# Reordering of the seven Winograd products in the FFN down projection, with matching changes to operand preparation, accumulation and output evacuation

A Trainium2 kernel in Tile, reviewed for correctness before it was run.

## The reference

~~~python
import math
import jax, jax.numpy as jnp
from jax import lax
import numpy as np
D_MODEL = 1024
BATCH = 1
SEQ = 1024
DEPTH = 1
ATTN_HEADS = 8
ATTN_KV_HEADS = 2
ATTN_HEAD_DIM = 64
ATTN_GROUP = ATTN_HEADS // ATTN_KV_HEADS
WINDOW = 128
ATTN_BLOCK = WINDOW
ATTN_Q_WIDTH = ATTN_HEADS * ATTN_HEAD_DIM
ATTN_KV_WIDTH = ATTN_KV_HEADS * ATTN_HEAD_DIM
MLSTM_HEADS = 4
MLSTM_QK_DIM = 64
MLSTM_V_DIM = 128
MLSTM_QK_WIDTH = MLSTM_HEADS * MLSTM_QK_DIM
MLSTM_V_WIDTH = MLSTM_HEADS * MLSTM_V_DIM
MLSTM_CHUNK = 128
CONV_WIDTH = 4
D_FF = -(-(8 * D_MODEL) // (3 * 256)) * 256
NORM_EPS = 1e-6
SPLIT_SIZES = (ATTN_Q_WIDTH, ATTN_KV_WIDTH, ATTN_KV_WIDTH,
               2 * MLSTM_QK_WIDTH, MLSTM_V_WIDTH,
               MLSTM_V_WIDTH, MLSTM_HEADS, MLSTM_HEADS,
               D_MODEL, D_MODEL)
IN_WIDTH = sum(SPLIT_SIZES)
kernel_name = "hybrid_swa_sink_alibi_mlstm_gated_swiglu"
def _split_points():
    pts, acc = [], 0
    for s in SPLIT_SIZES[:-1]:
        acc += s
        pts.append(acc)
    return pts
def rmsnorm(x, g):
    x32 = x.astype(jnp.float32)
    y = x32 * lax.rsqrt(jnp.mean(x32 * x32, axis=-1, keepdims=True) + NORM_EPS)
    return (y * g.astype(jnp.float32)).astype(x.dtype)
def alibi_slopes(n_heads):
    return jnp.exp2(-8.0 * jnp.arange(1, n_heads + 1, dtype=jnp.float32) / n_heads)
def sliding_window_attention(q, k, v, sinks):
    B, S, _ = q.shape
    W = ATTN_BLOCK
    nb = S // W
    qb = q.reshape(B, nb, W, ATTN_KV_HEADS, ATTN_GROUP, ATTN_HEAD_DIM)
    kb = k.reshape(B, nb, W, ATTN_KV_HEADS, ATTN_HEAD_DIM)
    vb = v.reshape(B, nb, W, ATTN_KV_HEADS, ATTN_HEAD_DIM)
    def with_prev(t):
        prev = jnp.pad(t, ((0, 0), (1, 0), (0, 0), (0, 0), (0, 0)))[:, :-1]
        return jnp.concatenate([prev, t], axis=2)
    kk, vv = with_prev(kb), with_prev(vb)
    s = jnp.einsum('bnqhgd,bnkhd->bhgnqk', qb, kk, preferred_element_type=jnp.float32)
    s = s * (ATTN_HEAD_DIM ** -0.5)
    qi = jnp.arange(W)[:, None]
    kj = jnp.arange(2 * W)[None, :]
    dist = qi - kj + W
    blk = jnp.arange(nb)[:, None, None]
    valid = (dist >= 0) & (dist < WINDOW) & ((blk > 0) | (kj >= W))
    slopes = alibi_slopes(ATTN_HEADS).reshape(ATTN_KV_HEADS, ATTN_GROUP)
    s = s - slopes[:, :, None, None, None] * dist.astype(jnp.float32)
    s = jnp.where(valid, s, -jnp.inf)
    sink = sinks.astype(jnp.float32).reshape(ATTN_KV_HEADS, ATTN_GROUP)[:, :, None, None, None]
    mx = jnp.maximum(jnp.max(s, axis=-1, keepdims=True), sink)
    p = jnp.exp(s - mx)
    p = p / (jnp.sum(p, axis=-1, keepdims=True) + jnp.exp(sink - mx))
    o = jnp.einsum('bhgnqk,bnkhd->bnqhgd', p.astype(v.dtype), vv)
    return o.reshape(B, S, ATTN_Q_WIDTH)
def causal_conv(x, w, b):
    S = x.shape[1]
    xp = jnp.pad(x, ((0, 0), (CONV_WIDTH - 1, 0), (0, 0)))
    out = xp[:, 0:S] * w[0]
    for j in range(1, CONV_WIDTH):
        out = out + xp[:, j:j + S] * w[j]
    return out + b
def mlstm_chunkwise(q, k, v, i_pre, f_pre):
    B, S, H, dk = q.shape
    dv = v.shape[-1]
    L = MLSTM_CHUNK
    nc = S // L
    def chunks(t):
        return t.astype(jnp.float32).reshape(B, nc, L, H, -1).transpose(1, 0, 3, 2, 4)
    def gchunks(t):
        return t.astype(jnp.float32).reshape(B, nc, L, H).transpose(1, 0, 3, 2)
    qs = chunks(q)
    ks = chunks(k) * (dk ** -0.5)
    vs = chunks(v)
    igs = gchunks(i_pre)
    lfs = gchunks(jax.nn.log_sigmoid(f_pre.astype(jnp.float32)))
    causal = jnp.tril(jnp.ones((L, L), dtype=bool))
    def step(carry, xs):
        C, n, m = carry
        qc, kc, vc, ic, lfc = xs
        b = jnp.cumsum(lfc, axis=-1)
        dlog = b[..., :, None] - b[..., None, :] + ic[..., None, :]
        dlog = jnp.where(causal, dlog, -jnp.inf)
        a = b + m[..., None]
        m_t = jnp.maximum(a, jnp.max(dlog, axis=-1))
        w_intra = jnp.exp(dlog - m_t[..., None])
        w_inter = jnp.exp(a - m_t)
        sc = jnp.einsum('bhtd,bhsd->bhts', qc, kc) * w_intra
        num = jnp.einsum('bhts,bhsv->bhtv', sc, vc) + w_inter[..., None] * jnp.einsum('bhtk,bhkv->bhtv', qc, C)
        nq = jnp.sum(sc, axis=-1) + w_inter * jnp.einsum('bhtk,bhk->bht', qc, n)
        h = num / jnp.maximum(jnp.abs(nq), jnp.exp(-m_t))[..., None]
        m_new = m_t[..., -1]
        w_state = jnp.exp(b[..., -1:] - b + ic - m_new[..., None])
        decay = jnp.exp(b[..., -1] + m - m_new)
        C_new = decay[..., None, None] * C + jnp.einsum('bhs,bhsk,bhsv->bhkv', w_state, kc, vc)
        n_new = decay[..., None] * n + jnp.einsum('bhs,bhsk->bhk', w_state, kc)
        return (C_new, n_new, m_new), h
    init = (jnp.zeros((B, H, dk, dv), jnp.float32),
            jnp.zeros((B, H, dk), jnp.float32),
            jnp.zeros((B, H), jnp.float32))
    _, hs = lax.scan(step, init, (qs, ks, vs, igs, lfs))
    return hs.transpose(1, 0, 3, 2, 4).reshape(B, S, H, dv)
def hybrid_layer(x, norm1_g, w_in, conv_w, conv_b, i_bias, f_bias, mlstm_norm_g, attn_sinks,
                 w_attn_branch, w_mlstm_branch, w_out, norm2_g, w_ffn_gate, w_ffn_up, w_ffn_down):
    B, S, _ = x.shape
    u = rmsnorm(x, norm1_g)
    proj = u @ w_in
    aq, ak, av, mqk, mv, mo, mi, mf, ga, gm = jnp.split(proj, _split_points(), axis=-1)
    ya = sliding_window_attention(aq, ak, av, attn_sinks) @ w_attn_branch
    qk = jax.nn.silu(causal_conv(mqk, conv_w, conv_b))
    mq, mk = jnp.split(qk, 2, axis=-1)
    h = mlstm_chunkwise(mq.reshape(B, S, MLSTM_HEADS, MLSTM_QK_DIM),
                        mk.reshape(B, S, MLSTM_HEADS, MLSTM_QK_DIM),
                        mv.reshape(B, S, MLSTM_HEADS, MLSTM_V_DIM),
                        mi + i_bias, mf + f_bias)
    h = rmsnorm(h, mlstm_norm_g.reshape(MLSTM_HEADS, MLSTM_V_DIM)).astype(x.dtype)
    h = h.reshape(B, S, MLSTM_V_WIDTH) * jax.nn.sigmoid(mo)
    ym = h @ w_mlstm_branch
    x = x + (jax.nn.sigmoid(ga) * ya + jax.nn.sigmoid(gm) * ym) @ w_out
    f = rmsnorm(x, norm2_g)
    x = x + (jax.nn.silu(f @ w_ffn_gate) * (f @ w_ffn_up)) @ w_ffn_down
    return x
def setup_inputs(seed: int = 0) -> dict:
    key = jax.random.key(seed)
    ks = jax.random.split(key, 20)
    f32 = jnp.float32
    def nrm(k, shape, scale):
        return jax.random.normal(k, shape, f32) * scale
    return {
        "x": nrm(ks[0], (BATCH, SEQ, D_MODEL), 1.0),
        "norm1_g": 1.0 + nrm(ks[1], (DEPTH, D_MODEL), 0.02),
        "w_in": nrm(ks[2], (DEPTH, D_MODEL, IN_WIDTH), D_MODEL ** -0.5),
        "conv_w": nrm(ks[3], (DEPTH, CONV_WIDTH, 2 * MLSTM_QK_WIDTH), CONV_WIDTH ** -0.5),
        "conv_b": nrm(ks[4], (DEPTH, 2 * MLSTM_QK_WIDTH), 0.01),
        "i_bias": nrm(ks[5], (DEPTH, MLSTM_HEADS), 0.1),
        "f_bias": jnp.linspace(3.0, 6.0, MLSTM_HEADS, dtype=f32)[None, :] + nrm(ks[6], (DEPTH, MLSTM_HEADS), 0.1),
        "mlstm_norm_g": 1.0 + nrm(ks[7], (DEPTH, MLSTM_V_WIDTH), 0.02),
        "attn_sinks": nrm(ks[8], (DEPTH, ATTN_HEADS), 0.5),
        "w_attn_branch": nrm(ks[9], (DEPTH, ATTN_Q_WIDTH, D_MODEL), ATTN_Q_WIDTH ** -0.5),
        "w_mlstm_branch": nrm(ks[10], (DEPTH, MLSTM_V_WIDTH, D_MODEL), MLSTM_V_WIDTH ** -0.5),
        "w_out": nrm(ks[11], (DEPTH, D_MODEL, D_MODEL), D_MODEL ** -0.5),
        "norm2_g": 1.0 + nrm(ks[12], (DEPTH, D_MODEL), 0.02),
        "w_ffn_gate": nrm(ks[13], (DEPTH, D_MODEL, D_FF), D_MODEL ** -0.5),
        "w_ffn_up": nrm(ks[14], (DEPTH, D_MODEL, D_FF), D_MODEL ** -0.5),
        "w_ffn_down": nrm(ks[15], (DEPTH, D_FF, D_MODEL), D_FF ** -0.5),
        "final_norm_g": 1.0 + nrm(ks[16], (D_MODEL,), 0.02),
    }
def reference(x, norm1_g, w_in, conv_w, conv_b, i_bias, f_bias, mlstm_norm_g, attn_sinks,
              w_attn_branch, w_mlstm_branch, w_out, norm2_g, w_ffn_gate, w_ffn_up, w_ffn_down,
              final_norm_g):
    for l in range(DEPTH):
        x = hybrid_layer(x, norm1_g[l], w_in[l], conv_w[l], conv_b[l], i_bias[l], f_bias[l],
                         mlstm_norm_g[l], attn_sinks[l], w_attn_branch[l], w_mlstm_branch[l],
                         w_out[l], norm2_g[l], w_ffn_gate[l], w_ffn_up[l], w_ffn_down[l])
    return rmsnorm(x, final_norm_g)
_drawn_inputs = setup_inputs
def setup_inputs(seed=0):
    import zlib
    import numpy as np
    out = dict(_drawn_inputs(seed))
    spreads = {}
    factors = {'norm1_g': 3.939,
     'conv_b': 30.729,
     'i_bias': 64.0,
     'mlstm_norm_g': 8.0,
     'attn_sinks': 32.361,
     'norm2_g': 4.062,
     'final_norm_g': 8.167}
    for name, (base, spread) in spreads.items():
        noise = np.random.default_rng([zlib.crc32(name.encode()), seed]).standard_normal(out[name].shape)
        drawn = base * np.exp(spread * noise) if base else spread * noise
        out[name] = __import__('jax').numpy.asarray(drawn.astype(out[name].dtype))
    for name, factor in factors.items():
        out[name] = (out[name] * factor).astype(out[name].dtype)
    return out
~~~

## The kernel before

This version passed the check below.

Parts that the change does not touch are left out, as marked.

~~~python
from contextlib import ExitStack
import numpy as np
import concourse.bass as bass
import concourse.tile as tile
from concourse import mybir
from concourse._compat import with_exitstack
F32 = mybir.dt.float32
F32R = mybir.dt.float32r
AF = mybir.ActivationFunctionType
ALU = mybir.AluOpType
PSUM = bass.MemoryType.PSUM
P = 128
S = 1024
D = 1024
FF = 2816
KD = D // P
NF = FF // P
NT = S // P
HALF = 512
EPS = 1e-6
BIG = 3.0e38
BF16 = mybir.dt.bfloat16
C_G1, C_G2, C_G3, C_GM, C_CW, C_CB, C_SINK, C_IB, C_FB, C_SEL, C_HM, C_END = 0, 8, 16, 24, 28, 44, 48, 56, 57, 58, 66, 70
@with_exitstack
def hybrid_block(ctx, tc, xT, xt, par, g3row, cst, abias, w_fm, w_mv, w_br, w_pr, w_dn, out):
    nc = tc.nc
    V, A, G, T = nc.vector, nc.scalar, nc.gpsimd, nc.tensor
    NB, NX = 37, 1032
    cp = ctx.enter_context(tc.tile_pool(name="cp", bufs=1))
    sb = ctx.enter_context(tc.tile_pool(name="sb", bufs=1))
    wp = ctx.enter_context(tc.tile_pool(name="wp", bufs=1))
    wk = ctx.enter_context(tc.tile_pool(name="wk", bufs=3))
    sm = ctx.enter_context(tc.tile_pool(name="sm", bufs=2))
    dr = ctx.enter_context(tc.tile_pool(name="dr", bufs=1, space=bass.MemoryType.DRAM))
    pm = ctx.enter_context(tc.tile_pool(name="pm", bufs=3, space=PSUM))
    ph_a = ExitStack()
    pa = ph_a.enter_context(tc.tile_pool(name="pa", bufs=2, space=PSUM))
    ph_0 = ExitStack()
    p0 = ph_0.enter_context(tc.tile_pool(name="p0", bufs=6))
    def blk(name, dtype=F32, n=1024):
        return sb.tile([P, n], dtype, name=name, tag="blk", bufs=NB)
    def work(name, dtype=F32):
        return wk.tile([P, HALF], dtype, name=name, tag="wk", bufs=3)
    def mm_ps():
        return pm.tile([P, HALF], F32, name="mm", tag="mm", bufs=3)
    def sc_ps():
        return pa.tile([P, HALF], F32, name="sc", tag="sc", bufs=2)
    def tp_ps():
        return pa.tile([P, HALF], F32, name="tp", tag="tp", bufs=2)
    def po_ps():
        return pa.tile([P, HALF], F32, name="po", tag="po", bufs=1)
    lo_eng = [V]
    def split(hi, lo, src, eng=V):
        A.activation(hi, src, AF.Copy)
        eng.tensor_tensor(lo, src, hi.bitcast(F32), ALU.subtract)
    def weights(src, nk, w=P):
        return weights_split(weights_load(src, nk * w), nk, w)
    def weights_load(src, n):
        raw = wp.tile([P, n], F32, name="wraw", tag="wraw", bufs=2)
        nc.sync.dma_start(out=raw, in_=src)
        return raw
    def weights_split(raw, nk, w=P, parts_at=None):
# ... lines 63 to 65 left out
        def part(c):
            hi = wp.tile([P, per * w], F32R, name="whi", tag="whi", bufs=5)
            lo = wp.tile([P, per * w], F32R, name="wlo", tag="wlo", bufs=5)
# ... lines 69 to 77 left out
    def product(ps, terms, between=None):
        n = len(terms)
        for i, (ah, al, bh, bl) in enumerate(terms):
            T.matmul(ps, ah, bh, start=(i == 0), stop=False)
            T.matmul(ps, ah, bl, start=False, stop=False)
            T.matmul(ps, al, bh, start=False, stop=(i == n - 1))
            if i == 1 and between:
                between()
    def hs(h):
# ... lines 87 to 93 left out
    prm = cp.tile([P, C_END], F32, name="prm")
    nc.sync.dma_start(out=prm, in_=par)
    ones = cp.tile([P, P], F32, name="ones")
    V.memset(ones, 1.0)
    nhalf = cp.tile([P, 8], F32, name="nhalf")
    V.memset(nhalf, -0.5)
    idn = cp.tile([P, P], F32, name="idn")
    msk = cp.tile([P, P], F32, name="msk")
    selr = cp.tile([64, 8], F32R, name="selr")
    nsink = cp.tile([P, 8], F32, name="nsink")
    Rt = cp.tile([P, S], F32, name="Rt")
    rstd1 = cp.tile([P, NT], F32, name="rstd1")
    def rstd_of(dst, ss, n, nt):
        V.tensor_scalar(dst[:, :nt], ss, 1.0 / n, EPS, ALU.mult, ALU.add)
        G.tensor_tensor(dst[:, :nt], dst[:, :nt], nhalf[:, :nt], ALU.pow)
    def rows_of(dst, rs, c0, ps):
        for t in range(4):
            T.matmul(ps[:, t * P:(t + 1) * P], rs[:, c0 + t:c0 + t + 1].to_broadcast([P, P]), idn, start=True, stop=True)
        A.activation(dst, ps, AF.Copy)
    ones_r = cp.tile([P, P], F32R, name="ones_r")
    A.activation(ones_r, ones, AF.Copy)
    warm = po_ps()
    for _ in range(6):
        T.matmul(warm, ones_r, ones_r[:, 0:1].to_broadcast([P, HALF]), start=True, stop=True)
    u, wq = [], [None] * 4
    xrs = [p0.tile([P, S], F32, name="xr", tag="x", bufs=6) for k in range(4)]
    wr = [wp.tile([P, 1024], F32, name="wraw", tag="wraw", bufs=2) for i in range(2)]
# ... lines 121 to 136 left out
    for k in range(KD):
# ... lines 138 to 140 left out
        for h, c in enumerate((hs(0), hs(1)) if k < 2 else (slice(0, S),)):
            A.activation(h_[:, c], xr[:, c], AF.Copy, scale=g)
            V.scalar_tensor_tensor(l_[:, c], xr[:, c], g, h_[:, c].bitcast(F32), ALU.mult, ALU.subtract)
            if k == 0:
# ... lines 145 to 148 left out
        if k + 4 < KD:
            xr = p0.tile([P, S], F32, name="xr", tag="x", bufs=6)
# ... lines 151 to 156 left out
    ss1 = sm.tile([P, 8], F32, name="ss1", bufs=1)
    for t in range(NT):
        x_ = p0.tile([P, S], F32, name="xt", tag="x", bufs=6)
# ... lines 160 to 162 left out
        else:
            V.tensor_tensor_reduce(x_, x_, x_, 1.0, 0.0, ALU.mult, ALU.add, ss1[:, t:t + 1])
    rstd_of(rstd1, ss1, D, NT)
    u_ = lambda k, h: (u[k][0][:, hs(h)], u[k][1][:, hs(h)])
# ... lines 167 to 171 left out
    for i in range(4):
        wt = wq[i] or weights(w_fm[i], KD)
        for h in range(2):
            if i == 3 and h == 1:
                continue
            qps.append(proj(wt, u_, KD, h, banks[2 * i + h]()))
# ... lines 178 to 188 left out
    for h in range(2):
# ... lines 190 to 192 left out
        for g in range(2):
            rows, rest = slice(g * 64, g * 64 + 64), slice(64 - g * 64, 128 - g * 64)
            kh, kl = khl[g][0][:, hs(h)], khl[g][1][:, hs(h)]
            A.activation(kh[rows], kf[rows], AF.Copy)
            A.activation(kh[rest], kf[rows], AF.Copy)
            V.tensor_tensor(kl[rows], kf[rows], kh[rows].bitcast(F32), ALU.subtract)
            V.tensor_copy(kl[rest], kl[rows].bitcast(F32))
# ... lines 200 to 202 left out
    for h in range(2):
        ps = proj(wt, u_, KD, h)
        A.activation(vT[:, hs(h)], ps, AF.Copy)
    def v_tokens(h):
        pt = tp_ps()
# ... lines 208 to 211 left out
        for t in range(4):
            i = h * 4 + t
            A.activation(vf[:, t * P:(t + 1) * P], pt[:, t * P:(t + 1) * P], AF.Copy, scale=rstd1[:, i:i + 1])
        v_ = blk("vhl", F32R).rearrange("p (a b d) -> p a b d", a=8, b=2)
        vf = vf.rearrange("p (a d) -> p a d", a=8)
# ... lines 217 to 219 left out
    ab = sb.tile([P, 2048], BF16, name="ab", tag="blk", bufs=NB)
# ... lines 221 to 224 left out
    pA = ph_a1.enter_context(tc.tile_pool(name="pA", bufs=2))
    o = [[None, None], [None, None]]
    st_a = {}
    def attn_a(n, g):
# ... lines 229 to 232 left out
        sv = pA.tile([P, 4, 256], F32, name="s", bufs=2)
        mx = sm.tile([P, 4], F32, name="mx")
        qs = pA.tile([P, 4, P], F32R, name="qs", bufs=2)
        for p in range(2):
            src, d = pv2(qT[half][p])[rows, :, pos:pos + P], slice(2 * p, 2 * p + 2)
            A.activation(qs[rows, d], src, AF.Copy)
            G.tensor_tensor(qs[rest, d], src, qs[rows, d].bitcast(F32), ALU.subtract)
        for p in range(2):
# ... lines 241 to 246 left out
            for i in range(2):
                hh = 2 * p + i
                V.tensor_tensor_reduce(sv[:, hh, c0:256], pv[:, i, c0:256], abv[:, g, hh, c0:256], 1.0, -BIG,
                                       ALU.add, ALU.max, mx[:, hh:hh + 1])
        sk = slice(g * 4, g * 4 + 4)
        nm = sm.tile([P, 4], F32, name="nm")
        V.scalar_tensor_tensor(nm, mx, -1.0, nsink[:, sk], ALU.mult, ALU.min)
        es = sm.tile([P, 4], F32, name="es")
        V.tensor_tensor(es, nm, nsink[:, sk], ALU.subtract)
        den = sm.tile([P, 4], F32, name="den")
# ... lines 257 to 259 left out
        A.activation(es, es, AF.Exp)
        V.tensor_tensor(den, den, es, ALU.add)
        V.reciprocal(den, den)
        for hh in range(4):
            G.tensor_scalar(sv[:, hh, c0:256], sv[:, hh, c0:256], den[:, hh:hh + 1], 1.0, ALU.mult, ALU.mult)
        st_a[n, g] = sv
    def attn_b(n, g):
# ... lines 267 to 269 left out
        sv = st_a.pop((n, g))
        if g == 0 and n % 4 == 0:
            for p in range(2):
                o[half][p] = blk("o")
        pts = {}
        for kb in range(k0, 2):
# ... lines 276 to 278 left out
            hi = pA.tile([P, HALF], F32R, name="pth", bufs=3)
            lo = pA.tile([P, HALF], F32R, name="ptl", bufs=3)
# ... lines 281 to 283 left out
    def attn_c(n, g):
# ... lines 285 to 289 left out
        for kb in range(k0, 2):
            i = n - 1 + kb
            for e in range(2):
                T.matmul(po, vhl[i // 4][:, (i % 4) * 2 + g], pts[kb][e], start=(kb == k0 and e == 0), stop=(kb == 1 and e == 1))
        ot = pA.tile([64, HALF], F32, name="ot", bufs=1)
        A.activation(ot, po[64:128], AF.Copy)
        for p in range(2):
            V.tensor_tensor(pv2(o[half][p])[rows, :, pos:pos + P], pv2(po[0:64, p * 256:(p + 1) * 256]),
                            pv2(ot[:, p * 256:(p + 1) * 256]), ALU.add)
    qk = [[None, None], [None, None]]
    def conv_items():
        for i in range(4):
            wt = weights(w_fm[6 + i], KD)
            cr = blk("cr")
            for h in range(2):
# ... lines 305 to 312 left out
                for j in range(2, -1, -1):
                    lag = 3 - j
                    z0 = lag if h == 0 else 0
                    dst = acc if j else res
                    if j == 0 and z0:
                        V.tensor_copy(res[:, 0:z0], acc[:, 0:z0])
                    V.scalar_tensor_tensor(dst[:, z0:], cr[:, h * HALF + z0 - lag:(h + 1) * HALF - lag], cw(j),
                                           acc[:, z0:], ALU.mult, ALU.add)
                yield
    gt = cp.tile([P, 64], F32, name="gt")
    vbv = []
    def mv_items():
        for grp in range(2):
# ... lines 326 to 328 left out
            for t in range(NT):
                if grp == 0 and t % 2 == 0:
                    vbv.append(blk("vb", F32, NX).rearrange("p (c h v) -> p c h v", c=2, h=4))
                ps = mm_ps()
# ... lines 333 to 338 left out
                vd = vbv[t // 2][:, t % 2, grp * 2:grp * 2 + 2]
                A.activation(vd[:, :, 0:128], pv2(ps[:, 0:256]), AF.Copy, scale=rstd1[:, t:t + 1])
                V.tensor_scalar(vd[:, :, 128], ps[:, 0:2], 1.0, 1.0, ALU.max, ALU.min)
                V.tensor_scalar(gt[:, grp * 32 + t * 4:grp * 32 + t * 4 + 4], ps[:, 256:260], rstd1[:, t:t + 1], None, ALU.mult)
# ... lines 343 to 356 left out
    gad = dr.tile([KD, P, S], F32, name="gad")
    gmd = dr.tile([KD, P, S], F32, name="gmd")
    od = dr.tile([2, 2, P, S], F32, name="od")
# ... lines 360 to 385 left out
    nmub = cp.tile([64, HALF], F32R, name="nmub")
    nmu = cp.tile([32, P], F32, name="nmu")
    gtok = cp.tile([P, 160], F32, name="gtok")
    def gates():
# ... lines 390 to 393 left out
        ip, f_, na, lf = (gv[r32, a, :] for a in range(4))
        V.tensor_scalar(ip, pg[r32, 0:P], prm[r32, C_IB:C_IB + 1], None, ALU.add)
        V.tensor_scalar(f_, pg[r32, P:2 * P], prm[r32, C_FB:C_FB + 1], None, ALU.add)
        V.scalar_tensor_tensor(na, f_, -1.0, f_, ALU.mult, ALU.min)
        A.activation(na, na, AF.Exp)
# ... lines 399 to 401 left out
        gw = pA.tile([P, NX], F32, name="gw", tag="Y", bufs=2)[:, 0:1024].rearrange("p (a t) -> p a t", a=8)
        z, wi, enm, wst, mu, b_, cz = (gw[r32, a, :] for a in range(7))
        V.tensor_tensor_scan(b_, ones[r32, :], lf, 0.0, ALU.mult, ALU.add)
        V.tensor_tensor(z, ip, b_, ALU.subtract)
        V.tensor_tensor_scan(cz, z, z, -BIG, ALU.max, ALU.max)
# ... lines 407 to 410 left out
        row = sm.tile([1, 64], F32, name="row", bufs=1)
        V.tensor_copy(row, pc[0:1, 0:64])
        mpr = sm.tile([1, 36], F32, name="mpr", bufs=1)
# ... lines 414 to 416 left out
        for h in range(4):
            V.tensor_tensor_scan(mv_[:, 1:9, h], rv[:, 1, :, h], rv[:, 0, :, h], 0.0, ALU.max, ALU.add)
        yield
        pc2 = po_ps()
        T.matmul(pc2[r32, 0:1], mpr[0:1, 0:32], ones[0:1, 0:1], start=True, stop=True)
        mp = sm.tile([32, 1], F32, name="mp", bufs=1)
# ... lines 423 to 425 left out
        A.activation(wi, mu, AF.Exp, bias=mp, scale=-1.0)
        V.tensor_tensor(na, b_, mu, ALU.add)
        A.activation(enm, na, AF.Exp, scale=-1.0)
        A.activation(wst, z, AF.Exp, bias=nmu[:, P - 1:P], scale=1.0)
# ... lines 430 to 433 left out
        nv = nmub.rearrange("p (h t) -> p h t", h=4)
        A.activation(nv[0:32], spread, AF.Copy)
        V.tensor_tensor(nv[32:64], spread, nv[0:32].bitcast(F32), ALU.subtract)
        dg = sm.tile([32, 32], F32, name="dg", bufs=1)
# ... lines 438 to 455 left out
    def ml_a(c):
        pw = mm_ps()
        T.matmul(pw, selr[:, c:c + 1].to_broadcast([64, P]), nmub, start=True, stop=True)
        x_ = pA.tile([P, NX], F32, name="wsw", tag="X", bufs=2)
        w_, sw = x_[:, 0:HALF], x_[:, HALF:1024]
        V.tensor_tensor(w_.rearrange("p (h t) -> p h t", h=4), pw.rearrange("p (h t) -> p h t", h=4),
                        msk.unsqueeze(1).to_broadcast([P, 4, P]), ALU.add)
        for h in range(4):
            A.activation(w_[:, slot(h)], w_[:, slot(h)], AF.Exp, bias=col(c, tz, h), scale=1.0)
# ... lines 465 to 472 left out
        if c < NT - 1:
# ... lines 474 to 476 left out
            kw = pA.tile([P, 256], F32, name="kw", bufs=2)
# ... lines 478 to 480 left out
    def ml_b(c):
        sw, kw = st_m.pop(c)
        vc = vbv[c // 2][:, c % 2]
        y_ = pA.tile([P, NX], F32, name="num", tag="Y", bufs=2)
# ... lines 485 to 487 left out
        if c > 0:
            for e in range(2):
# ... lines 490 to 493 left out
                for i in range(2):
                    A.activation(num[:, 2 * i + e], pqv[:, i], AF.Copy, scale=col(c, twi, 2 * i + e))
        if c < NT - 1:
            Cn = pA.tile([P, 2, 129], F32, name="C", bufs=2)
            for p in range(2):
# ... lines 499 to 502 left out
                for i in range(2):
# ... lines 504 to 506 left out
                    else:
                        V.scalar_tensor_tensor(Cn[r, p], Cc[r, p], col(c, tdec, 2 * p + i)[r], pcv[r, i], ALU.mult, ALU.add)
            C[0] = Cn
        for p in range(2):
# ... lines 511 to 516 left out
            else:
                V.tensor_tensor(num[:, 2 * p:2 * p + 2], pnv, num[:, 2 * p:2 * p + 2], ALU.add)
        den = sm.tile([P, 4], F32, name="mden")
        V.scalar_tensor_tensor(den, num[:, :, 128], -1.0, num[:, :, 128], ALU.mult, ALU.max)
        V.tensor_tensor(den, den, tenm[:, c * 4:c * 4 + 4], ALU.max)
        V.reciprocal(den, den)
        ssq = sm.tile([P, 4], F32, name="mss")
# ... lines 524 to 531 left out
    def ml_c(c):
# ... lines 533 to 538 left out
        A.activation(hT[c // 2].rearrange("p (h t) -> p h t", h=4)[:, :, (c % 2) * P:(c % 2 + 1) * P],
                     ph.rearrange("p (h t) -> p h t", h=4), AF.Copy)
    gates_ = gates()
    run(gates_)
# ... lines 543 to 548 left out
    pA = ph_a.enter_context(tc.tile_pool(name="pA2", bufs=2))
# ... lines 550 to 552 left out
    PG, PO, PF, PN = 0, 6, 10, 10 + 2 * NP2
    ORDER = (1, 6, 5, 7, 2, 3, 4)
    LA = 4
# ... lines 556 to 559 left out
    SEQ = first_two(PG, (1,), (2,), (5,), (6, 7), (3, 4)) + [(n, i) for n in range(PG + 2, PO) for i in ORDER]
    NSG = len(SEQ)
# ... lines 562 to 567 left out
    def operand(w, i, kt, R, k=1.0):
        (z11, z12), (z21, z22) = halves(R[2 * kt]), halves(R[2 * kt + 1])
        if i > 3:
            dst, a, b, op = {5: (z11, z11, z12, ALU.subtract), 6: (z11, z22, z11, ALU.add),
                             7: (z12, z12, z22, ALU.subtract), 4: (z21, z21, z11, ALU.subtract)}[i]
            (V if kt % 2 else G).tensor_tensor(dst, a, b, op)
# ... lines 574 to 581 left out
    U_ = {}
    def u_load(kt, late=False):
        for k in (2 * kt, 2 * kt + 1):
            scale = prm[:, C_G1 + k:C_G1 + k + 1]
            if late:
                U_[k] = [work("xz"), work("xz") if k == 2 * kt else half("xz", "hs", 3)]
                for h in range(2):
                    nc.sync.dma_start(out=U_[k][h], in_=xT[k, :, hs(h)])
                    A.activation(U_[k][h], U_[k][h], AF.Copy, scale=scale)
            else:
                U_[k] = blk("xz")
# ... lines 593 to 612 left out
    pb = ctx.enter_context(tc.tile_pool(name="pb", bufs=1, space=PSUM))
    pC = ctx.enter_context(tc.tile_pool(name="pC", bufs=1))
    def half(name, tag, bufs):
        return pC.tile([P, HALF], F32, name=name, tag=tag, bufs=bufs)
# ... lines 617 to 622 left out
    def st_ps():
        return pb.tile([P, HALF], F32, name="st", tag="st", bufs=2)
    def bank(s, i):
        if i == 3:
            return st_ps()
        if s == 0:
            return pm.tile([P, HALF], F32, name="mm", tag="mm", bufs=3)
        return pb.tile([P, HALF], F32, name="mb", tag="mb", bufs=3)
    raws, hl, sums = {}, {}, {}
    def load_pair(n):
        if n in raws or n >= PN:
            return
        r = [wp.tile([P, 1024], F32, name="wraw", tag="wraw", bufs=2)]
        odd = n < PO and n % 2
        r.append([half("wr2", "hs", 3), half("wr2", "hs", 3)] if odd else blk("wr2"))
        for i in range(2):
            if odd and i:
                for k in range(2):
                    nc.sync.dma_start(out=r[i][k], in_=w_pr[n, i, :, hs(k)])
# ... lines 642 to 644 left out
    def prep(g):
        n, i = SEQ[g]
        if (n, i) in ((PO, 4), (PO + 1, 4)):
            load_pair(n + 2)
        elif i == 6 and n + 1 not in (PG + 1, PF + 1) and not PO <= n + 1 <= PF:
            load_pair(n + 1)
        x11, x12, x21, x22 = raws[n]
        def s_(k, a, b):
            sums[n, k] = half("s_", "ws", 4)
            G.tensor_tensor(sums[n, k], a, b, ALU.add)
        if i in (5, 6) and (n, 5) not in sums:
            s_(5, x21, x22)
        if i == 6:
            s_(6, sums[n, 5], x11)
        elif i == 7:
            s_(7, x11, x21)
        elif i == 3:
            s_(3, x12, sums[n, 6])
        src = {1: x11, 2: x12, 4: x22}
        hi = wp.tile([P, HALF], F32R, name="whi", tag="whi", bufs=5)
        lo = wp.tile([P, HALF], F32R, name="wlo", tag="wlo", bufs=5)
        split(hi, lo, src[i] if i in src else sums[n, i])
        hl[n, i] = (hi, lo)
    def three(ps, xh, xl, zh, zl, start, stop, more):
        T.matmul(ps, xh, zh, start=start, stop=False, skip_group_check=more)
        T.matmul(ps, xh, zl, start=False, stop=False, skip_group_check=more)
        T.matmul(ps, xl, zh, start=False, stop=stop, skip_group_check=more)
    def seven(ps, n, i, more=False):
        hi, lo = hl.pop((n, i))
        z = z_of(n)
        for kt in range(4):
            c = slice(kt * P, (kt + 1) * P)
            zh, zl = z[i, kt]
            three(ps, hi[:, c], lo[:, c], zh, zl, kt == 0 and not more, kt == 3, more)
    bks, evs = {}, {}
    def product7(n, i, dst, out):
        s = n % 2
        b, e = bks.setdefault(n, {}), evs.setdefault(n, {})
        k = {1: 0, 2: 0, 6: 1, 7: 2, 4: 2, 5: 3, 3: 3}[i]
        more = i in (2, 3, 4)
        if not more:
            b[k] = bank(s, k)
        seven(b[k], n, i, more)
        if i == 1:
            e["v"] = ev_("v")
            A.activation(e["v"], b[0], AF.Copy)
        elif i == 6:
            V.tensor_tensor(e["v"], b[1], e["v"], ALU.subtract)
        elif i == 5:
            e["d5"] = ev_("d5")
            A.activation(e["d5"], b[3], AF.Copy)
        elif i == 7:
            e["w"] = ev_("w")
            V.tensor_tensor(e["w"], b[2], e["v"], ALU.add)
            G.tensor_tensor(e["w"], e["w"], e["d5"], ALU.subtract)
            out(n, 3, e["w"])
        elif i == 2:
            out(n, 0, b[0])
        else:
            ij = 1 if i == 3 else 2
            c = dst(n, ij)
            V.tensor_tensor(c, b[k], e["v"], ALU.subtract if i == 3 else ALU.add)
            out(n, ij, c)
    late = []
# ... lines 709 to 745 left out
    for g in range(NSG):
# ... lines 747 to 756 left out
        if n == PO - 1:
            if i == 1:
# ... lines 759 to 761 left out
                load_g(0)
            elif i in (5, 7, 2, 3):
                k = (5, 7, 2, 3).index(i)
                split_o(k // 2, k % 2)
# ... lines 766 to 778 left out
    for j in range(KD):
# ... lines 780 to 792 left out
        for h in range(2):
            ps = proj(wy, h_, 4, h)
            V.tensor_tensor(gmv[j][:, hs(h)], ps, gmv[j][:, hs(h)], ALU.mult)
            G.tensor_tensor(mg[j][:, hs(h)], gmv[j][:, hs(h)], mg[j][:, hs(h)], ALU.add)
        if j % 2:
            for i in (1, 5):
                operand("m", i, j // 2, mg)
    x2d = dr.tile([NT, P, D], F32, name="x2d")
    hd_ = dr.tile([7, NP2, P, HALF], F32, name="hd_")
    ss2 = cp.tile([P, NT, KD], F32, name="ss2")
    rstd2 = cp.tile([P, 8], F32, name="rstd2")
    F_, xres, later = {}, {}, []
    def to_tokens(xc, j, h):
        pt = bank(j // 2 % 2, 0)
        for t in range(4):
            T.transpose(pt[:, t * P:(t + 1) * P], xc[:, t * P:(t + 1) * P], idn)
        x_ = work("x2")
        for q in range(2):
            c = slice(q * 256, (q + 1) * 256)
            if q == 0:
                A.activation(x_[:, c], pt[:, c], AF.Copy)
            else:
                V.tensor_copy(x_[:, c], pt[:, c])
        for t in range(4):
            c = slice(t * P, (t + 1) * P)
            A.activation(pt[:, c], pt[:, c], AF.Square, accum_out=ss2[:, h * 4 + t, j:j + 1])
        nc.sync.dma_start(out=x2d[h * 4:(h + 1) * 4, :, j * P:(j + 1) * P].rearrange("t p c -> p t c"),
                          in_=x_.rearrange("p (t c) -> p t c", t=4))
    def load_res(n, ij):
        j, h = 2 * (n - PO) + ij // 2, ij % 2
        xres[n, ij] = half("xr", "hs", 3)
        nc.sync.dma_start(out=xres[n, ij], in_=xT[j, :, hs(h)])
    def out_x(n, ij, c):
        j, h = 2 * (n - PO) + ij // 2, ij % 2
        xc = c if ij else ev_("xc")
        (V if ij == 0 else G).tensor_tensor(xc, c, xres.pop((n, ij)), ALU.add)
        if j not in F_:
            F_[j] = blk("f")
        A.activation(F_[j][:, hs(h)], xc, AF.Copy, scale=prm[:, C_G2 + j:C_G2 + j + 1])
        later.append((xc, j, h))
        if len(later) > 2:
            to_tokens(*later.pop(0))
    sgs = {}
    def h_store(p, i, src):
        if i:
            nc.sync.dma_start(out=hd_[i - 1, p], in_=src)
    def h_sums(p, h):
        x11, x21, x12, x22 = (h[k] for k in range(4))
        def s_(i, a, b, op, eng):
            t = half("hs", "hs", 3)
            eng.tensor_tensor(t, a, b, op)
            h_store(p, i, t)
            return t
        s_(7, x11, x21, ALU.subtract, G)
        s1 = s_(5, x21, x22, ALU.subtract, G)
        s2 = s_(6, s1, x11, ALU.subtract, G)
        s_(3, x12, s2, ALU.add, V)
    def dst_h(n, ij):
        return sgs[n][ij] if n % 2 == 0 else ev_("c")
    def out_h(n, ij, c):
        dst = sgs[n][ij]
        if n % 2 == 0:
            (G if ij == 3 else V).tensor_tensor(dst, c, Rt[:, hs(ij % 2)], ALU.mult)
            A.activation(dst, dst, AF.Silu)
        else:
            (V if ij in (0, 2) else G).tensor_tensor(dst, c, dst, ALU.mult)
            h_store((n - PF) // 2, {0: 1, 1: None, 2: 2, 3: 4}[ij], dst)
            if ij == 2:
                h_sums((n - PF) // 2, sgs[n])
    DORD = (1, 5, 2, 3, 6, 7, 4)
    NC_ = 7 * NP2
    LD, LP = 6, 4
    draw, dop, sT, dtm = {}, {}, {}, {}
    def t_at(p):
        if (p // 2) not in sT:
            sT[p // 2] = blk("sT")
        return halves(sT[p // 2])[p % 2]
    def dload(c):
        i, p = DORD[c // NP2], c % NP2
        t = blk("ld")
        draw[c] = t
        nc.sync.dma_start(out=t[:, 0:HALF], in_=hd_[i - 1, p])
        def ld(k, j, dst=None):
            dst = ev_("lz") if dst is None else dst
            nc.sync.dma_start(out=dst, in_=w_dn[2 * p + k, :, hs(j)])
            return dst
        z = t[:, HALF:1024]
        if i in (1, 2, 3):
            ld(*{1: (0, 0), 2: (1, 0), 3: (1, 1)}[i], z)
        elif i == 5:
            dtm[c] = ld(0, 0), ld(0, 1)
        elif i == 7:
            dtm[c] = ld(1, 1), ld(0, 1)
        elif i == 6:
            dtm[c] = (ld(1, 1),)
        else:
            dtm[c] = (ld(1, 0),)
    def dprep(c):
        i, p = DORD[c // NP2], c % NP2
        t = draw.pop(c)
        z, tm = t[:, HALF:1024], dtm.pop(c, None)
        if i == 5:
            G.tensor_tensor(t_at(p), *tm, ALU.add)
            A.activation(z, t_at(p), AF.Copy)
        elif i == 6:
            G.tensor_tensor(t_at(p), tm[0], t_at(p), ALU.add)
            A.activation(z, t_at(p), AF.Copy)
        elif i == 7:
            G.tensor_tensor(z, *tm, ALU.add)
        elif i == 4:
            G.tensor_tensor(z, tm[0], t_at(p), ALU.add)
        hi, lo = blk("xzh", F32R), blk("xzl", F32R)
        split(hi, lo, t)
        dop[c] = hi, lo
    todo = [("m", i, kt, mg) for i in (6, 7, 2, 3, 4) for kt in range(4)]
    early_f = {(PO + 2, 5): [(1, 0)], (PO + 3, 1): [(1, 1)], (PO + 3, 5): [(5, 0)], (PO + 2, 6): [(5, 1)],
               (PO + 2, 7): [(6, 0)], (PO + 3, 6): [(6, 1)], (PO + 3, 7): [(7, 0), (7, 1)], (PO + 2, 2): [(1, 2), (3, 0)],
               (PO + 2, 3): [(3, 1), (5, 2)], (PO + 2, 4): [(6, 2)], (PO + 3, 2): [(1, 3), (7, 2)],
               (PO + 3, 3): [(5, 3)], (PO + 3, 4): [(6, 3), (7, 3)]}
    need = [(n + k, ij) for n in (PO, PO + 2) for k, ijs in ((0, (3,)), (1, (3,)), (0, (0, 1, 2)), (1, (0, 1, 2))) for ij in ijs]
    for _ in range(3):
        load_res(*need.pop(0))
    prep(NSG + 2)
    prep(NSG + 3)
    for g in range(NSG, len(SEQ)):
        n, i = SEQ[g]
        if g + LA < len(SEQ):
            prep(g + LA)
        if n < PF:
            if (n, i) in ((PF - 1, 7), (PF - 1, 2)):
                load_pair(PF + (i == 2))
            product7(n, i, lambda n, ij: ev_("c"), out_x)
            if i in (7, 2, 3, 4) and need:
                load_res(*need.pop(0))
            for i_, kt in early_f.get((n, i), ()):
                operand("f", i_, kt, F_)
            if (n, i) == (PF - 1, 4):
                todo = [("f", 2, kt, F_) for kt in range(4)] + [("f", 3, kt, F_) for kt in (2, 3)]
                todo += [("f", 4, kt, F_) for kt in range(4)]
        else:
            if i == 1 and n % 2 == 0:
                sgs[n] = sgs[n + 1] = [x for _ in range(2) for x in halves(blk("sg"))]
            if (n, i) == (PF, 7):
                for h in range(2):
                    rows_of(Rt[:, hs(h)], rstd2, h * 4, pm.tile([P, HALF], F32, name="mm", tag="mm", bufs=3))
            product7(n, i, dst_h, out_h)
            if later:
                to_tokens(*later.pop(0))
                if not later:
                    V.tensor_reduce(rstd2, ss2, mybir.AxisListType.X, ALU.add)
                    rstd_of(rstd2, rstd2, D, NT)
        if n == PN - 1 and i in (7, 2, 3):
            for c in {7: range(LP), 2: range(2), 3: range(2, LP)}[i]:
                (dload if i == 7 else dprep)(c)
        for _ in range(2):
            if todo:
                operand(*todo.pop(0))
    def dmm(ps, c, t, start, stop, more):
        (xh, zh), (xl, zl) = (halves(x) for x in dop[c])
        ts = slice(t * P, (t + 1) * P)
        three(ps, xh[:, ts], xl[:, ts], zh, zl, start, stop, more)
    def quarters(name):
        return [x for _ in range(2) for x in halves(blk(name))]
    for c in range(LP, LD):
        dload(c)
    g3 = blk("g3")
    nc.sync.dma_start(out=g3, in_=g3row)
    b1, b2 = None, None
    e, xo, ss3 = {}, {}, {}
    def load_x2(t):
        xo[t] = blk("xo")
        nc.sync.dma_start(out=xo[t], in_=x2d[t])
    def add_r(t, d, src):
        V.scalar_tensor_tensor(xo[t][:, hs(d)], src, rstd2[:, t:t + 1], xo[t][:, hs(d)], ALU.mult, ALU.add)
    def square(t, d):
        if t not in ss3:
            ss3[t] = sm.tile([P, 4], F32, name="ss3", bufs=4)
        A.activation(work("junk"), xo[t][:, hs(d)], AF.Square, scale=D ** -0.5, accum_out=ss3[t][:, d:d + 1])
    def finish(t):
        ss = ss3[t]
        rs = ss[:, 3:4]
        V.tensor_scalar(rs, ss[:, 0:1], ss[:, 1:2], EPS, ALU.add, ALU.add)
        G.tensor_tensor(rs, rs, nhalf[:, 0:1], ALU.pow)
        for d in range(2):
            x_ = xo[t][:, hs(d)]
            V.scalar_tensor_tensor(x_, x_, rs, g3[:, hs(d)], ALU.mult, ALU.mult)
            nc.sync.dma_start(out=out[0, t * P:(t + 1) * P, hs(d)], in_=x_)
    def evacuated(i, t, ps):
        if t == 0 and i in (1, 5, 3):
            e[i] = quarters("e")
        if i in (1, 5, 3):
            A.activation(e[i][t], ps, AF.Copy)
        elif i == 2:
            add_r(t, 0, ps)
            square(t, 0)
        elif i == 6:
            v, c12 = e[1][t], e[3][t]
            V.tensor_tensor(v, ps, v, ALU.add)
            V.tensor_tensor(c12, c12, v, ALU.subtract)
            add_r(t, 1, c12)
            square(t, 1)
            if t > 0:
                finish(t - 1)
        elif i == 7:
            w, c22 = e[1][t], e[5][t]
            V.tensor_tensor(w, ps, w, ALU.add)
            V.tensor_tensor(c22, c22, w, ALU.subtract)
            add_r(t + 4, 1, c22)
            add_r(t + 4, 0, w)
            square(t + 4, 1)
        else:
            add_r(t + 4, 0, ps)
            square(t + 4, 0)
            finish(t + 4)
    for q, i in enumerate(DORD):
        more = i in (2, 3)
        if i in (1, 6, 4):
            b1 = [bank(0, t) for t in range(4)]
        elif i in (5, 7):
            b2 = [bank(1, t) for t in range(4)]
        bs = b1 if i in (1, 2, 6, 4) else b2
        if i in (2, 7):
            if i == 7:
                finish(3)
            for t in range(4):
                load_x2(t if i == 2 else t + 4)
        tail = LP if i == 4 else 0
        for p in range(NP2):
            c = q * NP2 + p
            if c + LD < NC_:
                dload(c + LD)
            if c + LP < NC_:
                dprep(c + LP)
            if p < NP2 - tail:
                for t in range(4):
                    dmm(bs[t], c, t, p == 0 and not more, p == NP2 - 1, more)
        for t in range(4):
            for p in range(NP2 - tail, NP2):
                dmm(bs[t], q * NP2 + p, t, False, p == NP2 - 1, more)
            evacuated(i, t, bs[t])
def _layout(i):
    f = np.float32
    a = {k: np.asarray(v) for k, v in i.items()}
    x = a["x"][0]
    xT = np.ascontiguousarray(x.T).reshape(KD, P, S)
    par = np.zeros((P, C_END), f)
    par[:, C_G1:C_G1 + 8] = a["norm1_g"][0].reshape(8, P).T
    par[:, C_G2:C_G2 + 8] = a["norm2_g"][0].reshape(8, P).T
    par[:, C_G3:C_G3 + 8] = a["final_norm_g"].reshape(8, P).T
    par[:, C_GM:C_GM + 4] = a["mlstm_norm_g"][0].reshape(4, P).T
    par[:, C_CW:C_CW + 16] = a["conv_w"][0].reshape(4, 4, P).transpose(2, 1, 0).reshape(P, 16)
    par[:, C_CB:C_CB + 4] = a["conv_b"][0].reshape(4, P).T
    par[:, C_SINK:C_SINK + 8] = a["attn_sinks"][0][None, :]
    par[0:32, C_IB] = np.tile(a["i_bias"][0], 8)
    par[0:32, C_FB] = np.tile(a["f_bias"][0], 8)
    r = np.arange(64) % 32
    par[0:64, C_SEL:C_SEL + 8] = r[:, None] // 4 == np.arange(8)[None, :]
    par[0:64, C_HM:C_HM + 4] = r[:, None] % 4 == np.array([0, 2, 1, 3])[None, :]
    causal = np.arange(P)[:, None] <= np.arange(P)[None, :]
    cst = np.concatenate([np.eye(P, dtype=f), np.where(causal, 0.0, -1.0e30).astype(f)], axis=1)
    dist = (np.arange(P)[:, None] - np.arange(2 * P)[None, :] + P)
    valid = (dist >= 0) & (dist < P)
    slopes = np.exp2(-8.0 * np.arange(1, 9, dtype=f) / 8).astype(f)
    ab = np.stack([np.where(valid, -(sl * dist.astype(f)), -BIG).astype(f) for sl in slopes])
    import ml_dtypes
    abias = np.ascontiguousarray(ab.transpose(1, 0, 2)).reshape(P, 2048).astype(ml_dtypes.bfloat16)
    def cols(w):
        K, N = w.shape
        return np.ascontiguousarray(w.reshape(K // P, P, N // P, P).transpose(2, 1, 0, 3)).reshape(N // P, P, K)
    w = a["w_in"][0]
    aq = w[:, 0:512].reshape(D, 2, 4, 64).transpose(0, 2, 1, 3).reshape(D, 512)
    w_fm = cols(np.concatenate([aq, w[:, 512:1280], w[:, 2312:3336]], axis=1))
    mv = w[:, 1280:1792]
    g0 = np.concatenate([mv[:, 0:256], w[:, 2304:2308]], axis=1)
    g1 = np.concatenate([mv[:, 256:512], w[:, 2308:2312]], axis=1)
    w_mv = np.stack([g.reshape(2, 4, P, 260).transpose(0, 2, 1, 3).reshape(2, P, 1040) for g in (g0, g1)])
    wa = a["w_attn_branch"][0].reshape(2, 4, 64, D).transpose(1, 0, 2, 3).reshape(512, D)
    w_br = np.concatenate([cols(wa), cols(a["w_mlstm_branch"][0])], axis=0)
    pairs = lambda t: cols(t).reshape(t.shape[1] // 256, 2, P, 4, 2, P).transpose(0, 1, 2, 4, 3, 5).reshape(-1, 2, P, D)
    gu = np.stack([pairs(a[k][0]) for k in ("w_ffn_gate", "w_ffn_up")], axis=1).reshape(-1, 2, P, D)
    w_pr = np.concatenate([pairs(np.concatenate([w[:, 1792:2304], w[:, 3336:4360]], axis=1)), pairs(a["w_out"][0]), gu])
    w_dn = a["w_ffn_down"][0].reshape(NF, P, D)
    return [xT, x.reshape(NT, P, D), par, np.tile(a["final_norm_g"][None, :], (P, 1)), cst, abias, w_fm, w_mv, w_br, w_pr, w_dn]
_NAMES = ["xT", "xt", "par", "g3row", "cst", "abias", "w_fm", "w_mv", "w_br", "w_pr", "w_dn"]
def kernel(**inputs):
    import concourse.bacc as _bacc
    from concourse.bass_utils import run_bass_kernel_spmd as _run
    nc = _bacc.Bacc("TRN2", target_bir_lowering=False, num_devices=1, dynamic_dma_scratch_size=1024)
    arrays, args = {}, []
    for name, arr in zip(_NAMES, _layout(inputs)):
        arr = np.ascontiguousarray(arr)
        arrays[f"in_{name}_dram"] = arr
        args.append(nc.dram_tensor(f"in_{name}_dram", arr.shape, mybir.dt.from_np(arr.dtype), kind="ExternalInput").ap())
    args.append(nc.dram_tensor("out_0_dram", (1, S, D), F32, kind="ExternalOutput").ap())
# ... lines 1087 to 1091 left out
~~~

## The change

The down projection computes a 2×2 block product with seven products, and the change runs them in the order 1, 5, 3, 6, 7, 4, 2. Product 3 now follows product 5 directly in the same PSUM banks. Product 2 moves to the end in banks of its own, and the share of product 1 in C11 is added to the residual early, from its SBUF copy. The running weight sum in `t_at(p)` picks up w22 from the operand that product 3 loads anyway, so product 4 needs no extra load and product 6 loads only w21.

~~~diff
--- before.py
+++ after.py
@@ -858,9 +858,9 @@
             (V if ij in (0, 2) else G).tensor_tensor(dst, c, dst, ALU.mult)
             h_store((n - PF) // 2, {0: 1, 1: None, 2: 2, 3: 4}[ij], dst)
             if ij == 2:
                 h_sums((n - PF) // 2, sgs[n])
-    DORD = (1, 5, 2, 3, 6, 7, 4)
+    DORD = (1, 5, 3, 6, 7, 4, 2)
     NC_ = 7 * NP2
     LD, LP = 6, 4
     draw, dop, sT, dtm = {}, {}, {}, {}
     def t_at(p):
@@ -883,25 +883,21 @@
             dtm[c] = ld(0, 0), ld(0, 1)
         elif i == 7:
             dtm[c] = ld(1, 1), ld(0, 1)
         elif i == 6:
-            dtm[c] = (ld(1, 1),)
-        else:
             dtm[c] = (ld(1, 0),)
     def dprep(c):
         i, p = DORD[c // NP2], c % NP2
         t = draw.pop(c)
         z, tm = t[:, HALF:1024], dtm.pop(c, None)
         if i == 5:
             G.tensor_tensor(t_at(p), *tm, ALU.add)
-            A.activation(z, t_at(p), AF.Copy)
-        elif i == 6:
-            G.tensor_tensor(t_at(p), tm[0], t_at(p), ALU.add)
-            A.activation(z, t_at(p), AF.Copy)
         elif i == 7:
             G.tensor_tensor(z, *tm, ALU.add)
-        elif i == 4:
-            G.tensor_tensor(z, tm[0], t_at(p), ALU.add)
+        if i in (5, 6, 4):
+            A.activation(z, t_at(p), AF.Copy)
+        if i in (3, 6):
+            G.tensor_tensor(t_at(p), z if i == 3 else tm[0], t_at(p), ALU.add)
         hi, lo = blk("xzh", F32R), blk("xzl", F32R)
         split(hi, lo, t)
         dop[c] = hi, lo
     todo = [("m", i, kt, mg) for i in (6, 7, 2, 3, 4) for kt in range(4)]
@@ -977,47 +973,43 @@
             x_ = xo[t][:, hs(d)]
             V.scalar_tensor_tensor(x_, x_, rs, g3[:, hs(d)], ALU.mult, ALU.mult)
             nc.sync.dma_start(out=out[0, t * P:(t + 1) * P, hs(d)], in_=x_)
     def evacuated(i, t, ps):
-        if t == 0 and i in (1, 5, 3):
+        if t == 0 and i in (1, 5, 3, 6):
             e[i] = quarters("e")
         if i in (1, 5, 3):
             A.activation(e[i][t], ps, AF.Copy)
-        elif i == 2:
-            add_r(t, 0, ps)
-            square(t, 0)
+            if i == 3:
+                add_r(t, 0, e[1][t])
         elif i == 6:
-            v, c12 = e[1][t], e[3][t]
-            V.tensor_tensor(v, ps, v, ALU.add)
+            v, c12 = e[6][t], e[3][t]
+            V.tensor_tensor(v, ps, e[1][t], ALU.add)
             V.tensor_tensor(c12, c12, v, ALU.subtract)
             add_r(t, 1, c12)
             square(t, 1)
-            if t > 0:
-                finish(t - 1)
         elif i == 7:
-            w, c22 = e[1][t], e[5][t]
+            w, c22 = e[6][t], e[5][t]
             V.tensor_tensor(w, ps, w, ALU.add)
             V.tensor_tensor(c22, c22, w, ALU.subtract)
             add_r(t + 4, 1, c22)
             add_r(t + 4, 0, w)
             square(t + 4, 1)
         else:
-            add_r(t + 4, 0, ps)
-            square(t + 4, 0)
-            finish(t + 4)
+            t = t + 4 if i == 4 else t
+            add_r(t, 0, ps)
+            square(t, 0)
+            finish(t)
     for q, i in enumerate(DORD):
-        more = i in (2, 3)
+        more = i == 3
         if i in (1, 6, 4):
             b1 = [bank(0, t) for t in range(4)]
-        elif i in (5, 7):
+        elif i != 3:
             b2 = [bank(1, t) for t in range(4)]
-        bs = b1 if i in (1, 2, 6, 4) else b2
-        if i in (2, 7):
-            if i == 7:
-                finish(3)
+        bs = b1 if i in (1, 6, 4) else b2
+        if i in (3, 7):
             for t in range(4):
-                load_x2(t if i == 2 else t + 4)
-        tail = LP if i == 4 else 0
+                load_x2(t if i == 3 else t + 4)
+        tail = LP if i == 2 else 0
         for p in range(NP2):
             c = q * NP2 + p
             if c + LD < NC_:
                 dload(c + LD)
~~~

## The check

The check is the build for the chip, then a run in the instruction-level simulator with its race detector on. The run must end, and the outputs must be finite and agree with the reference within bounds. The ways it can end:

A. it passes
B. a data race: two accesses to the same memory (SBUF, PSUM or DRAM) that nothing orders, a PSUM bank conflict among them
C. a semaphore race: a wait that different increments can meet, or an increment or clear that is not ordered with a wait and can change what the wait sees
D. deadlock or hang: instructions wait on each other for ever, whether the build finds the cycle, the simulator stops, or the run times out
E. NaN or inf turns up in an output or on the way
F. wrong values: finite, but they differ from the reference by more than the check allows
G. a read of memory that was never written or still holds another tile's data, or an access out of bounds
H. the build refuses the kernel: no space, an operand or instruction that the hardware rules do not allow, or a check of the builder such as low-precision accumulation
I. the chip stops the program with an error

## The review, before the run

**Algebra of the operands.** With x and w as 2×2 blocks, the products need z5 = w11+w12, z3 = w22, z6 = w11+w12+w22, z7 = w22+w12, z4 = the sum of all four, and z2 = w21.
- `dprep` for 5 sets `t_at(p)` to w11+w12 and copies it to `z`.
- For 3, `z if i == 3 else tm[0]` adds the loaded w22.
- For 6, the copy to `z` stands before the update, so z6 is right. The update then adds w21 from `ld(1, 0)`.
- For 4, `z` is the full sum. For 2, `z` is loaded directly.

The order of `DORD` matches this chain, so it is safe.

**Algebra of the outputs.** C11 is M1 (`add_r(t, 0, e[1][t])`) plus M2 at the end. C12 = (M5+M3) − (M1+M6). With w = M1+M6+M7, C22 = M5 − w and C21 = w + M4. All four match the code. One extra fp32 rounding on C11 does no harm.

**PSUM.** The banks run b1 for 1, b2 for 5 and 3, b1 for 6, b2 for 7, b1 for 4 and b2 for 2. That takes 3 `mm`, 3 `mb` and 2 `st` banks, 8 in all. Product 3 accumulates on M5 with `more = i == 3`, after `A.activation(e[5][t], ps, AF.Copy)` has read it. The Trainium skill, page "PSUM — Partial Sum Buffer", allows a synchronised read in the middle of a group, and Tile orders the read and the next matmul. Safe.

**`blk` slots (37).** The operand pipeline peaks at 13: three `ld` tiles, four older hi/lo pairs and one new pair.
- In product 6: 13 + 6 `sT` + 8 `e` + 4 `xo` + 1 `g3` = 32.
- At the `load_x2` of product 7, even with `e[1]` and `e[3]` still held: 36.

This fits.

**`lz` tiles.** At most two per step over three steps, as before. Safe.

**DRAM.** `x2d` is still first read at q = 2, and all seven planes of `hd_` are still written. Safe.

**`ss3` slots: the least trusted place.** `square` still allocates `sm.tile([P, 4], F32, name="ss3", bufs=4)`, one tile per token block, and `finish(t)` is its last reader.

In the old order, `finish(t - 1)` ran inside product 6, and `finish(3)` ran before product 7's evacuation. At most four tiles were therefore live when blocks 4 to 7 began.

In the new order:
- Product 6 calls `square(t, 1)` for t = 0..3, which fills all four slots.
- Product 7 calls `square(t + 4, 1)`, which needs a fifth slot at t = 0 and eight by its end.
- `finish(0..3)` runs only in product 2, the last one, through `t = t + 4 if i == 4 else t`.

Reordering could help only if block 0 could finish before `square(4, 1)`. `finish(0)` reads `ss[:, 0:1]`, which `square(0, 0)` writes in product 2. That activation also writes `work("junk")`, a tile of tag `wk`.

The junk tile of `square(4, 1)` comes earlier in code order under the same tag, so it must be first written first. So `square(4, 1)` waits for a slot of `ss3[0..3]`, that slot waits for a `finish` of blocks 0 to 3, `finish` waits for the matching `square(t, 0)`, and that waits behind the junk of `square(4, 1)`. This is a closed cycle.

The V and PE work of products 7, 4 and 2 may still be scheduled, because PSUM is evacuated on V. None of it releases an `ss3` tile. Nothing in the change raises `bufs=4`, although the lifetimes now need 8. The scheduler should find this while building, before any value is computed.

**Remaining doubt.** The cycle rests on the four `ss3` slots being shared under one tag. The other `sm` tiles with only a name, such as `mx` in a loop with two buffers, are used the same way.

Chances: A 5%, B 1%, C 0.5%, D 90%, E 0.5%, F 1%, G 1%, H 0.7%, I 0.3%.

Forecast: D

## The result

The version deadlocked.

~~~text
DeadlockException: Deadlock detected!
Tile ss3_11016 (needed by I-11018, InstActivation from kernel.py::966) is waiting for a slot of tag 'ss3' (without tag= or offset=, a tile's tag is its name) of pool 'sm' (bufs=4); all of that tag's slots are held by ss3_10750, ss3_10756, ss3_10762, ss3_10768.
If the tiles on a line above must be live at the same time, raise bufs= for their tag or give some of them another tag.
  line 1079, in kernel: with tile.TileContext(nc) as tc:
~~~

## The repair

A later version passed the same check. Against the failing version:

~~~diff
--- before.py
+++ after.py
@@ -956,19 +956,19 @@
     b1, b2 = None, None
     e, xo, ss3 = {}, {}, {}
     def load_x2(t):
         xo[t] = blk("xo")
         nc.sync.dma_start(out=xo[t], in_=x2d[t])
     def add_r(t, d, src):
         V.scalar_tensor_tensor(xo[t][:, hs(d)], src, rstd2[:, t:t + 1], xo[t][:, hs(d)], ALU.mult, ALU.add)
     def square(t, d):
         if t not in ss3:
-            ss3[t] = sm.tile([P, 4], F32, name="ss3", bufs=4)
+            ss3[t] = gtok[:, P + 4 * t:P + 4 * t + 4]
         A.activation(work("junk"), xo[t][:, hs(d)], AF.Square, scale=D ** -0.5, accum_out=ss3[t][:, d:d + 1])
     def finish(t):
         ss = ss3[t]
         rs = ss[:, 3:4]
         V.tensor_scalar(rs, ss[:, 0:1], ss[:, 1:2], EPS, ALU.add, ALU.add)
         G.tensor_tensor(rs, rs, nhalf[:, 0:1], ALU.pow)
         for d in range(2):
             x_ = xo[t][:, hs(d)]
             V.scalar_tensor_tensor(x_, x_, rs, g3[:, hs(d)], ALU.mult, ALU.mult)
~~~

## Why

**The lines.** `square` takes its statistics tile from `sm.tile([P, 4], F32, name="ss3", bufs=4)`, one per token block and only if `t not in ss3`. The last reader of that tile is `finish(t)`. The change lengthened the lifetimes of blocks 0 to 3 and left `bufs=4` as it was.

**Before the change.** Product 2 ran third overall and opened blocks 0 to 3. Product 6 called `finish(t - 1)` as it went, and `finish(3)` stood at the head of product 7. When `square(4, 1)` needed a tile, the last readers of blocks 0 to 3 were all earlier in the code, so four slots were enough.

**After the change**, with `DORD = (1, 5, 3, 6, 7, 4, 2)`, the code order is:
1. Product 6 runs `square(t, 1)` for t = 0..3. This opens four tiles.
2. Product 7 runs `square(t + 4, 1)` for t = 0..3. This opens four more.
3. Product 4 runs `square(t + 4, 0)` and `finish(t + 4)`.
4. Product 2 runs `square(t, 0)` and `finish(t)`, the last reader of blocks 0 to 3.

**The message.** The holders are `ss3_10750`, `ss3_10756`, `ss3_10762` and `ss3_10768`. The waiter's tile and its activation are two numbers apart (11016 and 11018), with room for the `junk` tile between them. In product 6, each trip after the first adds two `V.tensor_tensor` and one `add_r` before the next `ss3` tile. That makes 3 + 3 = 6, the printed spacing.

So the holders are blocks 0 to 3. Tiles of one tag are first written in code order, so the fifth is block 4, which is `square(4, 1)` in product 7 at t = 0.

**The cycle.** The holders were opened in product 6, before the waiter in product 7, and their release lies in product 2, after it. `square(4, 1)` waits for a slot held by blocks 0 to 3. Such a slot is freed after `finish(t)` for that block. `finish(t)` reads `ss[:, 0:1]`, which `square(t, 0)` writes in product 2.

That activation also writes a `work("junk")` tile of tag `wk`. The `junk` tile of `square(4, 1)` is earlier under the same tag and is first written by the blocked activation, so `square(t, 0)` cannot pass it. The circle is closed, and the scheduler reports it while leaving `TileContext`.

**The repair.** One line changes: `ss3[t] = gtok[:, P + 4 * t:P + 4 * t + 4]`. For t = 0..7 the views cover columns 128 to 159 of the `[P, 160]` tile `gtok`. The eight views are disjoint and end exactly at its width.

`gtok` already has its slot in `cp`, so `square(4, 1)` no longer asks for one. This is a cure: all eight statistics exist at once and none overwrites another. It relies on the earlier contents of those columns being dead by then. The uses of `gtok` are mostly in lines left out, but the repaired version passed.

The rest of the change is not at fault. The order, the operand chain and the output formulas stand untouched in the passing version.

**An alternative.** `bufs=8` follows the message's own advice (not run). By the same argument `bufs=5` would not do (not run): block 4 is released only in product 4, behind the `junk` of `square(5, 1)` in product 7.

**Not settled.** Of the circle, the message prints only the slot wait and its holders. The link through `junk` is derived from the order rule for tags. Whether `bufs=8` would fit in memory is not shown.

## On a chip

The build stopped before there was a program, so nothing of this version could reach a chip. The skill page "Debugging Trainium Hangs" counts an unsatisfiable set of dependencies or semaphore waits among the usual meanings of a hang, so the same circle written by hand with waits would be expected to stall there too; no run shows it.

## The review in hindsight

The review named the fault and its letter. The step that decided it was listing, per product, where each `ss3` tile is opened and where `finish` last reads it: four opened in product 6, the fifth needed in product 7, and `finish(0..3)` only in product 2.

It then closed the escape through reordering. It traced `finish(0)` back to `square(0, 0)` and showed that its `work("junk")` tile stands behind the `junk` of `square(4, 1)` under the same tag.

Its stated doubt, whether a tile with only a name shares one tag, is answered by the message: "without tag= or offset=, a tile's tag is its name".

The places it called safe also stood up. The repaired version keeps the new order, the operand chain, the PSUM banks and the `blk` count, and it passed.

## What to carry to other kernels

When a change reorders stages, list for each pooled tile its first write and its last reader in the new code order, and compare the largest number alive with `bufs`. A tile that gathers partial results from two stages lives from the first stage to the last, so moving the last stage to the end can double the count although no allocation line changes. Before trusting the scheduler to reorder out of a shortage, check whether the releasing instruction, or one that it depends on, also needs a tile whose tag the blocked instruction must write first.
